# A change to a kernel

A Trainium2 kernel in raw Bass. Each change is traced through the code before it is run; then its result is given, and at the end why.

## The inputs

From the reference program:

~~~python
D_MODEL = 2048
BATCH = 1
SEQ = 128
DEPTH = 2
DEC_BATCH = 1
DEC_SEQ = 512
PAST_LEN = 128
GRID_W = 64
HEAD_DIM = 128
ATT_HEADS = 8
ATT_KV_HEADS = 2
ATT_WIDTH = ATT_HEADS * HEAD_DIM
KV_WIDTH = ATT_KV_HEADS * HEAD_DIM
CONV_WIDTH = D_MODEL // 4
GLA_HEADS = 4
GLA_DK = 64
GLA_DV = 128
GLA_KW = GLA_HEADS * GLA_DK
GLA_VW = GLA_HEADS * GLA_DV
GLA_RANK = 16
GLA_TAU = 16.0
GLA_CHUNK = 64
Q_BLOCK = 128
ROPE_THETA = 10000.0
EPS = 1e-6
MIX_WIDTH = ATT_WIDTH + CONV_WIDTH + GLA_VW
PROJ_SIZES = (ATT_WIDTH, KV_WIDTH, KV_WIDTH, ATT_WIDTH,
              CONV_WIDTH, CONV_WIDTH, CONV_WIDTH, CONV_WIDTH,
              GLA_KW, GLA_KW, GLA_VW, GLA_VW, 2 * GLA_RANK)
SPLIT_POINTS = tuple(int(s) for s in np.cumsum(PROJ_SIZES)[:-1])
IN_WIDTH = sum(PROJ_SIZES)
kernel_name = "hybrid_diffusion_prefix_trunk_step"
_drawn_inputs = setup_inputs
def setup_inputs(seed: int = 0) -> dict:
    key = jax.random.key(seed)
    ks = jax.random.split(key, 20)
    f32 = jnp.float32
    nrm = lambda k, s: jax.random.normal(k, s, f32)
    return {
        "x_prompt": nrm(ks[0], (BATCH, SEQ, D_MODEL)),
        "x_sample": nrm(ks[1], (DEC_BATCH, DEC_SEQ, D_MODEL)),
        "cache_k": nrm(ks[2], (DEC_BATCH, DEPTH, PAST_LEN, ATT_KV_HEADS, HEAD_DIM)),
        "cache_v": nrm(ks[3], (DEC_BATCH, DEPTH, PAST_LEN, ATT_KV_HEADS, HEAD_DIM)),
        "state_gla": 0.5 * nrm(ks[4], (DEC_BATCH, DEPTH, 2, GLA_HEADS, GLA_DK, GLA_DV)),
        "c": nrm(ks[5], (DEC_BATCH, D_MODEL)),
        "c_ctx": nrm(ks[6], (D_MODEL,)),
        "w_mod": 0.5 * nrm(ks[7], (DEPTH, D_MODEL, 3 * D_MODEL)) * D_MODEL ** -0.5,
        "b_mod": 0.01 * nrm(ks[8], (DEPTH, 3 * D_MODEL)),
        "norm_w": 1.0 + 0.02 * nrm(ks[9], (DEPTH, D_MODEL)),
        "w_in": nrm(ks[10], (DEPTH, D_MODEL, IN_WIDTH)) * D_MODEL ** -0.5,
        "q_norm_w": 1.0 + 0.02 * nrm(ks[11], (DEPTH, HEAD_DIM)),
        "k_norm_w": 1.0 + 0.02 * nrm(ks[12], (DEPTH, HEAD_DIM)),
        "conv_w": nrm(ks[13], (DEPTH, 3, CONV_WIDTH)) * 3 ** -0.5,
        "gla_a_up": nrm(ks[14], (DEPTH, 2, GLA_RANK, GLA_KW)) * GLA_RANK ** -0.5,
        "gla_a_bias": 0.1 * nrm(ks[15], (DEPTH, 2, GLA_KW)),
        "gla_norm_w": 1.0 + 0.02 * nrm(ks[16], (DEPTH, GLA_DV)),
        "w_out": nrm(ks[17], (DEPTH, MIX_WIDTH, D_MODEL)) * MIX_WIDTH ** -0.5,
        "final_norm_w": 1.0 + 0.02 * nrm(ks[18], (D_MODEL,)),
    }
def setup_inputs(seed=0):
    import zlib
    import numpy as np
    out = dict(_drawn_inputs(seed))
    spreads = {}
    factors = {'cache_k': 8.0,
     'cache_v': 8.0,
     'state_gla': 8.0,
     'q_norm_w': 8.0,
     'k_norm_w': 8.516,
     'gla_norm_w': 8.0,
     'final_norm_w': 8.019}
    for name, (base, spread) in spreads.items():
        noise = np.random.default_rng([zlib.crc32(name.encode()), seed]).standard_normal(out[name].shape)
        drawn = base * np.exp(spread * noise) if base else spread * noise
        out[name] = __import__('jax').numpy.asarray(drawn.astype(out[name].dtype))
    for name, factor in factors.items():
        out[name] = (out[name] * factor).astype(out[name].dtype)
    return out
~~~

## The kernel

This version passes the check below. Parts that the changes do not touch are left out, as marked.

~~~python
from contextlib import ExitStack
import numpy as np
import concourse.bass as bass
from concourse import mybir
F32 = mybir.dt.float32
F32R = mybir.dt.float32r
ALU = mybir.AluOpType
ACT = mybir.ActivationFunctionType
AX = mybir.AxisListType
P = 128
SEQ, DEC, PAST = 128, 512, 128
TOK = DEC + SEQ
TT = TOK // P
DEPTH = 2
D = 2048
KT = D // P
# ... lines 17 to 27 left out
EPS = 1e-6
ATT_W, KV_W, CONV_W, GKW, GVW = HEADS * HD, KVH * HD, D // 4, GLA_H * DK, GLA_H * DV
# ... lines 30 to 37 left out
CHUNK_K = 2
CHUNKS = KT // CHUNK_K
FRONT_CHUNKS = CHUNKS * len(FRONT)
RING = 4
# ... lines 42 to 48 left out
assert HEADS == HALF_K
MOD_T = 3 * KT
MOD_N = 512
MOD_CHUNKS = 2 * D // MOD_N
BLOCKS = KT // (MOD_N // P)
BLOCK_K = MOD_N // P
BLOCK_C = BLOCK_K // CHUNK_K
# ... lines 56 to 63 stand in the diff
    return MOD_STEP if l + 1 < DEPTH else GATE_STEP
MOD_SPAN = FRONT_CHUNKS - CHUNKS
def quarters_at(chunk):
    j = chunk - CHUNKS
# ... lines 68 to 73 left out
def halves_before(chunk):
    due = [CHUNKS - RING if h < 2 else QUARTER_CHUNK[2 * (h - 2) + 1] + RING + 1 for h in range(2 * UNITS)]
# ... lines 76 to 111 left out
def backbone(nc, io):
    with ExitStack() as ctx:
        def sb(name, shape, dtype=F32, stack=ctx):
            return stack.enter_context(nc.sbuf_tensor(name, shape, dtype))
        s = {name: ctx.enter_context(nc.semaphore(name)) for name in NAMES}
        proj_dram = nc.dram_tensor("proj_scratch", [T_LR + 1, P, TOK], F32)
        x_dram = nc.dram_tensor("x_scratch", [P, KT, TOK], F32)
        ident = sb("ident", [P, P])
        rotate = sb("rotate", [P, P])
        ones = sb("ones", [P, P])
# ... lines 122 to 130 left out
        x_sq, x_var, x_tmp, x_r0, x_rs = (sb(n, [P, TT]) for n in ("x_sqs", "x_var", "x_tmp", "x_r0", "x_rs"))
        xf = sb("xf", [P, KT, TOK])
# ... lines 133 to 137 left out
        rstd = sb("rstd", [P, TOK])
        r_a = sb("r_a", [P, TOK])
        r_b = sb("r_b", [P, TOK])
        with ExitStack() as proj_space:
# ... lines 142 to 166 left out
            with ExitStack() as first_x:
                x_hat = ps_("x_hat", [P, KT, TOK], F32, first_x)
# ... lines 169 to 176 left out
            kraw, kn, ksq, vraw = (xf[:, HEADS + 4 + i, :] for i in range(4))
# ... lines 178 to 183 left out
            t1, t2 = ps_("t1", [P, DEC]), ps_("t2", [P, DEC])
            qr = ps_("qr", [P, DEC])
# ... lines 186 to 189 left out
        xt = [r_a, r_b]
        prompt_cols, prompt_rows = r_a[:, 0:GROUP_N].rearrange("p (a t) -> p a t", t=SEQ), r_b[:, 0:GROUP_N]
        with ExitStack() as ends:
            xtok = sb("xtok", [P, TT, D], F32, ends)
            with ExitStack() as last:
                ytok = sb("ytok", [P, TT, D], F32, last)
        mod_rows = [sq_sum[:, 0:MOD_N], r_b[:, 0:MOD_N]]
        psP = [ctx.enter_context(nc.psum_tensor(f"psP{i}", [P, 1024], F32)) for i in range(2)]
        psT = ctx.enter_context(nc.psum_tensor("psT", [P, 1024], F32))
        psO = ctx.enter_context(nc.psum_tensor("psO", [P, 1024], F32))
        FIRST, SECOND = HEADS, HEADS + OUT_PAIRS
        per_layer = HEADS + 2 * OUT_PAIRS
        latent_ps = [psP[m // 2][:, m % 2 * 512:m % 2 * 512 + DEC] for m in range(GROUP_T)]
        prompt_ps, turned_ps, sums_ps = psT[:, 0:GROUP_N], psT[:, 512:512 + GROUP_N], psO
        def ring(pair, n):
# ... lines 205 to 210 stand in the diff
            return psT if f in (1, 3, 7) else psO
        def arrive(eng):
            eng.drain().then_inc(s["phase_over"], 1)
# ... lines 214 to 217 left out
        def _(sp):
            for name, dst in (("ident", ident[:]), ("rotate", rotate[:])):
# ... lines 220 to 223 left out
            for i in range(TT):
                src = io["x_sample"][0, i * P:(i + 1) * P, :] if i < TT - 1 else io["x_prompt"][0]
                sp.dma_start(xtok[:, i, :], src).then_inc(s["x_in"], 16)
# ... lines 227 to 232 left out
            def mod_block(t):
                for q in range(4):
                    sp.wait_ge(s[f"wmod_used{q}"], t + SEED)
                    sp.dma_start(wmod[q][:], wm[:, q * KT // 4:(q + 1) * KT // 4, mod_at(t) * P:mod_at(t) * P + MOD_N])\
                        .then_inc(s[f"wmod_in{q}"], 16)
            def front_chunk(l, n):
                at = n + l * FRONT_CHUNKS
                first, k = FRONT[n // CHUNKS][0], n % CHUNKS * CHUNK_K
                if n < RING:
                    sp.wait_ge(s[f"split{n // 2}"], l * per_layer + SEED)
                else:
# ... lines 244 to 254 stand in the diff
                part = slice(hf * KT // 2, (hf + 1) * KT // 2)
                sp.wait_ge(s[("mod_half", "mod_acc")[hf]], u + l * UNITS + SEED)
                sp.dma_start(mraw[hf][:, :, 0:GATE_STEP * P], own[:, part, u * (GATE_STEP * P) + 2 * D:(u + 1) * (GATE_STEP * P) + 2 * D])\
# ... lines 258 to 262 left out
            for l in range(DEPTH):
                occ = l * per_layer
                w_in = io["w_in"][l].rearrange("(k p) n -> p k n", p=P)
                if l > 0:
# ... lines 267 to 282 stand in the diff
                sp.dma_start(raw[0][:, :, 0:LR_W], w_in[:, :, T_LR * P:T_LR * P + LR_W]).then_inc(s["lr_in"], 16)
                sp.wait_ge(s["lr_split"], 2 * l + 2)
                weight_pair(w_in, T_CH, 0, occ)
                def group_in(g):
                    kv = g + l * KVH
                    sp.wait_ge(s["k_normed"], kv + SEED)
                    sp.dma_start(kraw[:], proj_dram[g + T_AK]).then_inc(s["k_in"], 16)
                    sp.wait_ge(s["kv_turned"], kv + SEED)
# ... lines 291 to 297 stand in the diff
                for h in range(HEADS):
                    hd = h + l * HEADS
                    sp.wait_ge(s["q_sq"], hd + SEED)
# ... lines 301 to 314 left out
                def old_x(j, i):
                    sp.dma_start(old[j % 2][:], x_dram[:, bass.ds(i * 2 + j % 2, 1), :].rearrange("p a t -> p (a t)"))\
# ... lines 317 to 377 left out
            for q in range(4):
                part = slice(q * D // 4, (q + 1) * D // 4)
                sp.wait_ge(s["x_taken"], KT + (q + 1) * KT // 4)
# ... lines 381 to 385 left out
        def _(pe):
            def spread(out, lhsT, rhs, start=True, stop=True):
                pe.matmul(out[:, 0:512], lhsT, rhs[:, 0:512], start=start, stop=stop)
                return pe.matmul(out[:, 512:TOK], lhsT, rhs[:, 512:TOK], start=start, stop=stop)
            pe.wait_ge(s["ones_set"], 1)
            pe.wait_ge(s["consts_in"], 16 * 5)
            pe.transpose(psO[:, 512:512 + 3 * KT], head_rows[:], ident[0:3 * KT, 0:3 * KT]).then_inc(s["rows_turned"], 1)
            def mod_quarter(t, q):
                if q == 0 and t >= 2:
                    pe.wait_ge(s["mod_row"], t - 1)
# ... lines 396 to 400 left out
            def mod_turn(t):
                pe.wait_ge(s["mod_row"], t + 1)
                pe.wait_ge(s["mod_taken"], t + SEED)
                for j in range(BLOCK_K):
                    mm = pe.matmul(mod_back[:, 2 * j:2 * j + 2], mod_rows[t % 2][:, j * P:(j + 1) * P], fold[:, 0:2],
                                   start=True, stop=True)
                mm.then_inc(s["mod_turned"], 1)
            pe.wait_ge(s["rows_in"], 16 * 7 * DEPTH)
            for l in range(DEPTH):
                pe.transpose(psP[l][:, 0:ROWS], rows[l][0:ROWS, :], ident[0:ROWS, 0:ROWS]).then_inc(s["rows_turned"], 1)
# ... lines 411 to 414 left out
            for k in range(KT):
                if k >= 2:
                    pe.wait_ge(s["x_taken"], k - 1)
                for i in range(TT):
                    mm = pe.transpose(psP[k % 2][:, i * P:(i + 1) * P], xtok[:, i, k * P:(k + 1) * P], ident[:])
                mm.then_inc(s["embed_turned"], 1)
# ... lines 421 to 431 stand in the diff
                n = 3 * first
                for k in range(first, last):
# ... lines 434 to 442 left out
            def front_piece(l, n, m):
                g, c = l * len(FRONT) + n // CHUNKS, n % CHUNKS
                whole, rest = ring(high, n), ring(low, n)
                if m == 0:
                    pe.wait_ge(s["chunk_split"], n + l * FRONT_CHUNKS + 1)
                    if n < CHUNKS:
                        pe.wait_ge(s["x_split"], KT * l + (c + 1) * CHUNK_K + SEED)
                if m < GROUP_T:
                    if c == 0 and n > 0:
                        pe.wait_ge(s["latent_taken"], (g - 1) * GROUP_T + m + 1)
                    cols = slice(m * P, (m + 1) * P)
                    for kk in range(CHUNK_K):
                        k = c * CHUNK_K + kk
                        for w, x in ((whole, x_high), (whole, x_low), (rest, x_high)):
                            mm = pe.matmul(latent_ps[m], w[:, kk, cols], x[:, k, 0:DEC],
                                           start=(k == 0 and w is whole and x is x_high), stop=(k == KT - 1 and w is rest))
                    if c == CHUNKS - 1:
# ... lines 460 to 469 left out
            def block_piece(n):
                front_piece(0, n // PIECES, n % PIECES)
# ... lines 472 to 504 left out
            def mod_sums(l, u):
                pe.wait_ge(s["mod_acc"], u + l * UNITS + 1 + SEED)
                pe.wait_ge(s["mod_taken"], u + l * UNITS + MOD_CHUNKS + SEED)
                for n in range(mod_step(l)):
                    for v in range(2):
                        mm = pe.matmul(sums_ps[:, 2 * n + v:2 * n + v + 1], macc[u % 2][:, v, n * P:(n + 1) * P],
                                       ones[:, 0:1], start=True, stop=True)
                mm.then_inc(s["mod_summed"], 1)
            for l in range(DEPTH):
                occ = l * per_layer
                if l > 0:
# ... lines 516 to 522 stand in the diff
                            mod_quarter(t, q)
                            if t % 2 == 1 and q == 0:
                                mod_turn(t - 1)
# ... lines 526 to 533 stand in the diff
                for n in range(FRONT_CHUNKS):
                    if l > 0 or n >= CHUNKS:
                        for m in range(PIECES):
                            front_piece(l, n, m)
                    if n >= CHUNKS and n % CHUNKS == 1:
                        turn_prompt(l * len(FRONT) + n // CHUNKS - 1)
# ... lines 540 to 547 left out
                for g in range(KVH):
# ... lines 549 to 552 left out
                    spread(psO, ones[:], ksq).then_inc(s["k_stat"], 1)
# ... lines 554 to 556 left out
                    pe.matmul(psO[:, 0:DEC], rotate[:], kn[:, 0:DEC], start=True, stop=True).then_inc(s["k_rot"], 1)
# ... lines 558 to 614 left out
                with pe.Fori(0, PAIRS) as pr:
# ... lines 616 to 629 left out
                    for z in range(2):
                        spread(psP[z], aup[:, z, :], lr).then_inc(s["g_logit"], 1)
# ... lines 632 to 686 left out
                    for hh in range(2):
                        pe.wait_ge(s["g_osq"], gp * 2 + hh + 1)
                        pe.wait_ge(s["g_ovar"], gp * 2 + hh + SEED)
                        spread(psT, ones[:], stage[hh]).then_inc(s["g_ostat"], 1)
# ... lines 691 to 700 left out
            spread(psO, ones[:], sq_sum).then_inc(s["stat_summed"], 1)
            for k in range(KT):
                pe.wait_ge(s["y_scaled"], k + 1)
                if k >= 2:
                    pe.wait_ge(s["x_taken"], KT + k - 1)
                for i in range(TT):
                    mm = pe.transpose(psP[k % 2][:, i * P:(i + 1) * P], xf[:, k, i * P:(i + 1) * P], ident[:])
                mm.then_inc(s["embed_turned"], 1)
        @block.scalar
        def _(act):
            act.wait_ge(s["rows_turned"], 1)
            act.activation(head[:], psO[:, 512:512 + 3 * KT], ACT.Copy).then_inc(s["head_ready"], 1)
# ... lines 713 to 715 left out
            def ln_exp(src, tmp, out, ready, n, exp_sem):
                act.wait_ge(s[ready], n + (SEED if ready in SEEDED else 0))
                act.activation(tmp, src, ACT.Ln).then_inc(s[exp_sem], 1)
                act.wait_ge(s[exp_sem], 2 * n - 1)
                act.activation(out, tmp, ACT.Exp, scale=-0.5).then_inc(s[exp_sem], 1)
            def mod_row(t):
                act.wait_ge(s["wmod_used3"], t + 1 + SEED)
                if t >= 2:
                    act.wait_ge(s["mod_turned"], t - 1)
                act.activation(mod_rows[t % 2], mod_ps[t % 2], ACT.Copy).then_inc(s["mod_row"], 1)
            def mod_take(t):
                act.wait_ge(s["mod_turned"], t + 1)
                act.activation(mod_raw[:, 0, mod_at(t):mod_at(t) + BLOCK_K, :].rearrange("p a b -> p (a b)"), mod_back,
                               ACT.Copy).then_inc(s["mod_taken"], 1)
            for l in range(DEPTH):
                for at, src in (
# ... lines 732 to 737 left out
                    act.dma_start(rows[l][at:at + src.shape[0], :], src).then_inc(s["rows_in"], 16)
            for l in range(DEPTH):
                act.wait_ge(s["rows_turned"], l + 2)
                act.activation(vecs[:, l, :], psP[l][:, 0:ROWS], ACT.Copy).then_inc(s["vecs_ready"], 1)
            act.wait_ge(s["x_in"], 16 * TT)
            for i in range(TT):
                act.activation(ytok[:, i, :], xtok[:, i, :], ACT.Square, accum_out=x_sq[:, i:i + 1]).then_inc(s["x_squared"], 1)
            ln_exp(x_var[:], x_tmp[:], x_r0[:], "stat_var", 1, "stat_exp")
            for l in range(DEPTH):
# ... lines 747 to 750 left out
                def cast_chunk(n):
                    at = n + l * FRONT_CHUNKS
                    act.wait_ge(s[f"chunk_in{n % RING}"], 16 * (at // RING + 1))
                    if n >= RING:
                        act.wait_ge(s["chunk_done"], at - RING + 1)
                    act.activation(ring(high, n), ring(raw, n), ACT.Copy).then_inc(s["chunk_cast"], 1)
                def take_group(g):
                    first, gate = FRONT[g]
                    n = l * len(FRONT) + g
                    for m in range(GROUP_T):
# ... lines 761 to 763 left out
                        act.activation(stage[m % 2][:, 0:DEC], latent_ps[m], ACT.Silu if gate else ACT.Copy)\
                            .then_inc(s["latent_taken"], 1)
                        act.wait_ge(s["latent_taken"], tile + 1)
                        act.dma_start(proj_dram[first + m][:, 0:DEC], stage[m % 2][:, 0:DEC])\
                            .then_inc(s[f"stored{m % 2}"], 16)
                    act.wait_ge(s["chunk_done"], (n + 1) * CHUNKS)
                    act.wait_ge(s["prompt_turned"], n)
                    act.activation(prompt_rows, prompt_ps, ACT.Silu if gate else ACT.Copy).then_inc(s["prompt_taken"], 1)
                def store_prompt(g):
# ... lines 773 to 775 left out
                    act.activation(r_a[:, 0:GROUP_N], turned_ps, ACT.Copy).then_inc(s["prompt_back"], 1)
                    act.wait_ge(s["prompt_back"], n + 1)
                    act.dma_start(proj_dram[first:first + GROUP_T].rearrange("a p t -> p a t")[:, :, DEC:TOK], prompt_cols)\
                        .then_inc(s["prompt_stored"], 16)
                def mod_sums_take(u):
# ... lines 781 to 783 left out
                    if l + 1 < DEPTH:
                        m = act.activation(mod_raw[:, l + 1, u * NEXT_STEP:(u + 1) * NEXT_STEP, :]
# ... lines 786 to 801 stand in the diff
                            act.wait_ge(s[f"scaled{slot}"], k // 2 + 1)
                            if k >= 2:
                                act.wait_ge(s["x_split"], k - 1 + SEED)
                            for v, part in ((0, slice(0, DEC)), (1, slice(DEC, TOK))):
# ... lines 806 to 814 stand in the diff
                    act.wait_ge(s["mod_ready"], 2 * l + BLOCKS)
                for k in range(KT) if l > 0 else ():
                    slot = k % 2
                    act.wait_ge(s[f"scaled{slot}"], k // 2 + l * KT // 2 + 1)
                    if slot == 1:
                        act.wait_ge(s["x_split"], k - 1 + l * KT + SEED)
                    for v, part in ((0, slice(0, DEC)), (1, slice(DEC, TOK))):
                        act.activation(stage[slot][:, part], xt[slot][:, part], ACT.Identity, bias=mod[:, k, v:v + 1],
                                       scale=mod_a[:, k, v:v + 1]).then_inc(s[f"shifted{slot}"], 1)
                    if k >= CAST_FROM and k % 2 == 0:
                        cast_chunk(RING + (k - CAST_FROM) // 2)
                act.wait_ge(s["x_split"], KT * (l + 1) + SEED)
                for n in range(RING + (KT - CAST_FROM) // 2, FRONT_CHUNKS + RING):
                    if n < FRONT_CHUNKS:
                        cast_chunk(n)
                    if n > CHUNKS and n % CHUNKS == RING - 2:
                        take_group(n // CHUNKS - 1)
                    if n > CHUNKS and n % CHUNKS == RING + 1 and n < FRONT_CHUNKS:
                        store_prompt(n // CHUNKS - 1)
# ... lines 834 to 842 left out
                for g in range(KVH):
# ... lines 844 to 849 left out
                    if g == 0:
                        act.wait_ge(s["lr_done"], 2 * l + 1)
                        act.activation(stage[0][0:LR_W, :], psP[0][0:LR_W, AT:AT + TOK], ACT.Copy).then_inc(s["lr_done"], 1)
# ... lines 853 to 856 left out
                    act.activation(newk[:], psT[:, 0:P], ACT.Copy).then_inc(s["kv_ready"], 1)
                    act.activation(keys[:, DEC:KEYS], psT[:, P:2 * P], ACT.Copy).then_inc(s["kv_ready"], 1)
# ... lines 859 to 868 left out
                    with act.Fori(0, GROUP) as h:
# ... lines 870 to 882 left out
                        def take(i):
# ... lines 884 to 888 left out
                            else:
                                act.activation(probs_p[:], psT[:, 0:P], ACT.Copy).then_inc(s["pt_copied"], 1)
                        def take_tile(slot):
# ... lines 892 to 894 left out
                            act.activation(stage[slot][:], psP[0][:, AT:AT + TOK], ACT.Copy).then_inc(s[f"taken{slot}"], 1)
# ... lines 896 to 915 left out
                with act.Fori(0, PAIRS) as pr:
# ... lines 917 to 951 left out
                    for hh in range(2):
                        act.wait_ge(s["g_o"], gp * 2 + hh + 1)
                        act.activation(stage[hh][:], psP[hh][:, 0:TOK], ACT.Square).then_inc(s["g_osq"], 1)
# ... lines 955 to 964 left out
                with act.Fori(0, HALF_K) as k:
                    act.activation(operand_high[:, bass.ds(k, 1), :], xf[:, bass.ds(k + HALF_K, 1), :], ACT.Copy)\
                        .then_inc(s["mix_high"], 1)
                with act.Fori(0, OUT_PAIRS) as i:
                    for slot in range(2):
                        act.wait_ge(s[f"taken{slot}"], i + occ + SECOND + 1 + SEED)
                        act.wait_ge(s["x_acc"], i * 2 + (slot + l * (KT + 1)) + SEED)
                        act.activation(xt[slot][:], xf[:, bass.ds(i * 2 + slot, 1), :].rearrange("p a b -> p (a b)"),
                                       ACT.Square).then_inc(s["x_sq"], 1)
                act.wait_ge(s["g_saved"], 32 * PAIRS * (l + 1) + SEED)
            fence(act, FENCES * DEPTH)
            ln_exp(r_a[:], rstd[:], r_b[:], "stat_var", DEPTH + 1, "stat_exp")
            for k in range(KT):
                act.wait_ge(s["embed_turned"], KT + k + 1)
                act.activation(ytok[:, :, k * P:(k + 1) * P], psP[k % 2][:, 0:TOK].rearrange("p (a b) -> p a b", b=P),
                               ACT.Copy).then_inc(s["x_taken"], 1)
        @block.vector
        def _(dve):
            dve.memset(ones[:], 1.0).then_inc(s["ones_set"], 1)
            for part in mod_ps:
# ... lines 985 to 993 stand in the diff
                dve.wait_ge(s[step_sem], base + 1)
# ... lines 995 to 1016 stand in the diff
                dve.tensor_copy(high[slot][:], raw[slot][:]).then_inc(s[f"high{slot}"], 1)
                dve.wait_ge(s[f"high{slot}"], i + whole + 1)
                dve.tensor_tensor(low[slot][:], raw[slot][:], high[slot][:].bitcast(F32), ALU.subtract)\
                    .then_inc(s[f"split{slot}"], 1)
            def split_quarter(slot, quarter, n, quarters):
# ... lines 1022 to 1024 left out
                part = slice(quarter * KT // 4, (quarter + 1) * KT // 4)
# ... lines 1026 to 1030 left out
            def split_half(j, n, whole):
                slot, part = j % 2, slice(j // 2 % 2 * HALF_K, (j // 2 % 2 + 1) * HALF_K)
# ... lines 1033 to 1038 left out
            def mix_low(at):
                with dve.Fori(0, HALF_K) as k:
                    dve.wait_ge(s["mix_high"], k + (at + 1))
                    dve.tensor_tensor(operand_low[:, bass.ds(k, 1), :], xf[:, bass.ds(k + at % KT, 1), :],
# ... lines 1043 to 1085 left out
            for l in range(DEPTH):
# ... lines 1087 to 1090 left out
                def chunk_low(n):
                    dve.wait_ge(s["chunk_cast"], n + l * FRONT_CHUNKS + 1)
                    dve.tensor_tensor(ring(low, n), ring(raw, n), ring(high, n).bitcast(F32), ALU.subtract)\
                        .then_inc(s["chunk_split"], 1)
                def mod_sum(parts, count, first, width):
                    for part in parts:
                        dve.tensor_tensor(mod[:, part], mod_raw[:, l, part], vecs[:, l, R_BMOD:R_BMOD + MOD_T][:, part]
                                          .unsqueeze(2).to_broadcast([P, part.stop - part.start, 2]), ALU.add)\
                            .then_inc(s["mod_added"], 1)
                    dve.wait_ge(s["mod_added"], count)
                    dve.scalar_tensor_tensor(mod_a[:, first:first + width], mod[:, KT + first:KT + first + width, :], 1.0,
                                             vecs[:, l, R_NORM + first:R_NORM + first + width].unsqueeze(2)
                                             .to_broadcast([P, width, 2]), ALU.add, ALU.mult).then_inc(s["mod_ready"], 1)
                if l > 0:
                    dve.wait_ge(s["mod_taken"], MOD_CHUNKS + l * UNITS + SEED)
                    mod_sum([slice(0, 2 * KT)], 2 * BLOCKS + l, 0, KT)
                    norm_factor(psO, l)
                def scale_even(i):
                    dve.tensor_tensor(xt[0][:], xf[:, i * 2, :], rstd[:], ALU.mult).then_inc(s["scaled0"], 1)
                def split_x(slot, i):
                    k = i * 2 + slot
                    dve.wait_ge(s[f"shifted{slot}"], i * 2 + l * KT + 2)
                    dve.tensor_copy(x_high[:, k, :], stage[slot][:]).then_inc(s[f"x_high{slot}"], 1)
                    dve.wait_ge(s[f"x_high{slot}"], i + l * KT // 2 + 1 + SEED)
# ... lines 1115 to 1136 stand in the diff
                        chunk_low(n)
                for i in range(KT // 2) if l > 0 else ():
                    split_x(0, i)
# ... lines 1140 to 1142 left out
                    if i < RING - 2:
                        chunk_low(i + 2)
                    if 2 * i >= CAST_FROM:
                        chunk_low(RING + i - CAST_FROM // 2)
                for n in range(RING + (KT - CAST_FROM) // 2, FRONT_CHUNKS):
                    chunk_low(n)
# ... lines 1149 to 1151 left out
                dve.wait_ge(s["chunk_done"], (l + 1) * FRONT_CHUNKS)
                dve.tensor_copy(high[0][:, :, 0:LR_W], raw[0][:, :, 0:LR_W]).then_inc(s["lr_split"], 1)
                dve.wait_ge(s["lr_split"], 2 * l + 1)
# ... lines 1155 to 1161 stand in the diff
                    dve.wait_ge(s["k_stat"], kv + 1 + SEED)
                    dve.tensor_scalar(r_a[:], psO[:, 0:TOK], 1.0 / HD, EPS, ALU.mult, ALU.add).then_inc(s["k_var"], 1)
                    refine(rstd[:], r_a[:], r_b[:], ksq[:], "k_exp", kv + 1, "k_n", kv * 3).then_inc(s["k_n"], 1)
                    dve.wait_ge(s["k_n"], kv * 3 + 3)
                    dve.wait_ge(s["kv_turned"], kv + SEED)
                    dve.scalar_tensor_tensor(kn[:], kraw[:], vecs[:, l, R_K:R_K + 1], rstd[:], ALU.mult, ALU.mult)\
# ... lines 1168 to 1173 left out
                    dve.tensor_tensor(t2[:], psO[:, 0:DEC], sin[:], ALU.mult).then_inc(s["k_r"], 1)
                    dve.wait_ge(s["k_normed"], kv + 1 + SEED)
                    dve.tensor_tensor(t1[:], kn[:, 0:DEC], cos[:], ALU.mult).then_inc(s["k_r"], 1)
                    dve.tensor_copy(keys[:, KEYS:], kn[:, DEC:TOK]).then_inc(s["k_r"], 1)
                    dve.wait_ge(s["k_r"], kv * 3 + 3)
                    dve.tensor_tensor(keys[:, 0:DEC], t1[:], t2[:], ALU.add).then_inc(s["k_roped"], 1)
                    with dve.Fori(0, GROUP) as h:
# ... lines 1181 to 1185 left out
                        dve.tensor_tensor(t1[:], qw[:, 0:DEC], cos[:], ALU.mult).then_inc(s["q_r"], 1)
                        split_quarter(1, 0, n, hd)
                        dve.wait_ge(s["q_rot"], hd + 1 + SEED)
                        dve.tensor_tensor(t2[:], psO[:, 0:DEC], sin[:], ALU.mult).then_inc(s["q_r"], 1)
# ... lines 1190 to 1192 left out
                        dve.tensor_tensor(qr[:], t1[:], t2[:], ALU.add).then_inc(s["q_roped"], 1)
                        split_quarter(1, 1, n, hd)
                        refine(inv[:], qv[:], qa[:], mx_[:], "q_exp", hd + 1, "q_n", hd * 4).then_inc(s["q_n"], 1)
# ... lines 1196 to 1223 left out
                        dve.tensor_tensor(xf[:, bass.ds(g * GROUP + h, 1), :].rearrange("p a b -> p (a b)"),
                                          psO[:, 0:TOK], ag[:], ALU.mult).then_inc(s["gated"], 1)
                fence(dve, FENCES * l + 2)
                dve.memset(aup[:], 0.0).then_inc(s["aup_clear"], 1)
                dve.wait_ge(s["mod_taken"], MOD_CHUNKS + (l + 1) * UNITS + SEED)
                dve.tensor_tensor(mod[:, 2 * KT:], mod_raw[:, l, 2 * KT:], vecs[:, l, R_BMOD + 2 * KT:R_BMOD + MOD_T]
                                  .unsqueeze(2).to_broadcast([P, KT, 2]), ALU.add).then_inc(s["mod_ready"], 1)
                mix_low(l * KT)
                dve.wait_ge(s["mod_ready"], 2 * l + 1 + BLOCKS)
                with dve.Fori(0, PAIRS) as pr:
# ... lines 1234 to 1295 left out
                    for i in range(TT):
# ... lines 1297 to 1301 left out
                        dve.tensor_tensor(att_s[:, i], att_m[:, :, 0], att_m[:, :, 1], ALU.add).then_inc(s["g_summed"], 1)
# ... lines 1303 to 1322 left out
                    def spread_taken(hh):
                        dve.wait_ge(s["g_ostat"], gp * 2 + hh + 1)
                        dve.tensor_scalar(r_a[:], psT[:, 0:TOK], 1.0 / DV, EPS, ALU.mult, ALU.add).then_inc(s["g_ovar"], 1)
                    spread_taken(0)
                    for hh in range(2):
                        n = gp * 2 + hh
                        refine(rstd[:], r_a[:], r_b[:], sq_sum[:], "g_oexp", n + 1, "g_on", n * 4).then_inc(s["g_on"], 1)
# ... lines 1330 to 1335 left out
                        dve.tensor_tensor(xf[:, bass.ds(pr * 2 + (KT - GLA_H + hh), 1), :].rearrange("p a b -> p (a b)"),
# ... lines 1337 to 1342 left out
                def finish(i, last=False):
                    for f in range(4):
# ... lines 1345 to 1347 left out
                        add_product(lambda part: xf[:, bass.ds(i * 4 + f, 1), part].rearrange("p a b -> p (a b)"),
                                    psP[f % 2], f, i * 4 + f, i * 2 + (f // 2 + occ + SECOND),
# ... lines 1350 to 1354 left out
            norm_factor(psO, DEPTH)
            for k in range(KT):
                dve.scalar_tensor_tensor(xf[:, k, :], xf[:, k, :], head[:, 2 * KT + k:2 * KT + k + 1], rstd[:],
                                         ALU.mult, ALU.mult).then_inc(s["y_scaled"], 1)
        @block.gpsimd
        def _(pool):
# ... lines 1361 to 1372 stand in the diff
                    pool.wait_ge(s["x_high1"], i + l * KT // 2 + SEED)
                    pool.tensor_tensor(xt[1][:], xf[:, i * 2 + 1, :], rstd[:], ALU.mult).then_inc(s["scaled1"], 1)
# ... lines 1375 to 1381 stand in the diff
                    pool.wait_ge(s["conv_in"], n * 48 + 48)
                    for at, part in ((1, slice(0, DEC)), (2 + DEC, slice(DEC, TOK))):
                        pool.tensor_tensor(cu[:, at:at + part.stop - part.start], cin[:, 2, part], cin[:, 0, part], ALU.mult)\
# ... lines 1385 to 1396 left out
                    pool.tensor_tensor(ct[0][:], ct[0][:], ct[1][:], ALU.add).then_inc(s["conv_sum"], 1)
# ... lines 1398 to 1400 left out
                    pool.tensor_tensor(ct[0][:], ct[0][:], ct[1][:], ALU.add).then_inc(s["conv_sum"], 1)
                    pool.wait_ge(s["conv_sum"], n * 5 + 5)
                    for at, part in ((0, slice(0, DEC)), (1 + DEC, slice(DEC, TOK))):
                        pool.tensor_tensor(xf[:, bass.ds(j + HEADS, 1), part].rearrange("p a b -> p (a b)"),
# ... lines 1405 to 1409 left out
                with pool.Fori(0, OUT_PAIRS) as i:
                    for slot in range(2):
                        n = i * 2 + (l * KT + slot)
                        pool.wait_ge(s["x_sq"], n + 1)
                        pool.wait_ge(s["x_acc"], n + l + 1 + SEED)
                        pool.tensor_tensor(sq_sum[:], sq_sum[:], xt[slot][:], ALU.add).then_inc(s["x_acc"], 1)
# ... lines 1416 to 1443 left out
def kernel(**inputs):
# ... lines 1445 to 1450 left out
    for name, a in given.items():
        arrays[f"in_{name}_dram"] = a
        io[name] = nc.dram_tensor(f"in_{name}_dram", a.shape, mybir.dt.from_np(a.dtype), kind="ExternalInput").ap()
    for name, shape in _OUTS.items():
        io[name] = nc.dram_tensor(f"out_{name}_dram", shape, F32, kind="ExternalOutput").ap()
# ... lines 1456 to 1458 left out
~~~

## The check

Each version is built for the chip and then run in the instruction-level simulator with its race detector on. The run must end, and the outputs must be finite and agree with the reference within bounds. A version can fail by a data race, a semaphore race, a deadlock, NaN or inf, wrong values, a read of memory that it has not written, or a refusal by the build. The simulator fills memory that was never written with NaN and refuses most reads of bytes that still belong to an earlier tile.

## Change 1, to the kernel above

~~~diff
--- before.py
+++ after.py
@@ -56,8 +56,11 @@
 def mod_at(t):
     return (KT if t % 2 == 0 else 0) + t // 2 * BLOCK_K
 PIECES = GROUP_T + 1
-PIECES_AFTER = [0, 1, 1, 2, 1, 2, 1, 2]
-assert sum(PIECES_AFTER) == BLOCK_C * PIECES and len(PIECES_AFTER) == 8
+PIECES_AFTER, PIECES_LAST = [0, 1, 1, 1, 1, 1, 1, 0], 4
+assert sum(PIECES_AFTER) + PIECES_LAST == BLOCK_C * PIECES and len(PIECES_AFTER) == 8
+SAVES = 8
+SAVE_K = KT // SAVES
+SAVE_AT = {CHUNKS + RING + 2 * i: i for i in range(SAVES)}
 GATE_STEP, NEXT_STEP = KT // UNITS, 2 * KT // UNITS
 MOD_STEP = GATE_STEP + NEXT_STEP
 def mod_step(l):
@@ -205,6 +208,7 @@
             at = n % RING
             return pair[at // 2][:, at % 2 * KT // 2:(at % 2 + 1) * KT // 2, :].rearrange("p a b -> p (a b)")\
                 .rearrange("p (k n) -> p k n", n=GROUP_N)
+        rs_ps = [psT[:, 0:512], psO[:, 512 + 2 * P:512 + 3 * P]]
         mod_ps, mod_back = [psT[:, 512:512 + MOD_N], psO[:, 0:MOD_N]], psO[:, 512:512 + 2 * BLOCK_K]
         block = ctx.enter_context(nc.Block())
         def fill_place(f):
@@ -244,11 +248,9 @@
                     sp.wait_ge(s["chunk_split"], at - RING + 1)
                 sp.dma_start(ring(raw, n), io["w_in"][l].rearrange("(k p) n -> p k n", p=P)
                              [:, k:k + CHUNK_K, first * P:first * P + GROUP_N]).then_inc(s[f"chunk_in{n % RING}"], 16)
-            mod_block(0)
-            for t in range(1, MOD_CHUNKS):
-                for n in {1: (0, 1), 2: (2, 3), 4: (4, 5), 6: (6, 7)}.get(t, ()):
-                    front_chunk(0, n)
+            for t in range(MOD_CHUNKS):
                 mod_block(t)
+                front_chunk(0, t)
             def mod_weights(l, h):
                 own = io["w_mod"][l].rearrange("(k p) n -> p k n", p=P)
                 u, hf = h // 2, h % 2
@@ -267,16 +269,16 @@
                     for n in range(RING):
                         front_chunk(l, n)
                     sp.wait_ge(s["phase_over"], 4 * (FENCES * l))
-                    sp.dma_start(x_dram[:], xf[:]).then_inc(s["x_saved"], 16)
                 else:
+                    sp.wait_ge(s["x_taken"], KT)
                     for q in range(4):
                         sp.wait_ge(s[f"wmod_used{q}"], MOD_CHUNKS + SEED)
                 for n in range(RING, FRONT_CHUNKS):
                     for h in halves_before(n):
                         mod_weights(l, h)
-                    if l == 0 and n == CHUNKS + RING:
-                        sp.wait_ge(s["x_taken"], KT)
-                        sp.dma_start(x_dram[:], xf[:]).then_inc(s["x_saved"], 16)
+                    if n in SAVE_AT:
+                        part = slice(SAVE_AT[n] * SAVE_K, (SAVE_AT[n] + 1) * SAVE_K)
+                        sp.dma_start(x_dram[:, part], xf[:, part]).then_inc(s["x_saved"], 16)
                     if l > 0 or n >= CHUNKS:
                         front_chunk(l, n)
                 sp.wait_ge(s["chunk_split"], (l + 1) * FRONT_CHUNKS)
@@ -291,7 +293,7 @@
                     sp.dma_start(vraw[:], proj_dram[g + T_AV]).then_inc(s["v_in"], 16)
                     sp.dma_start(ck[:], io["cache_k"][0, l, :, g, :]).then_inc(s["ck_in"], 16)
                 sp.wait_ge(s["phase_over"], 4 * (FENCES * l + 1))
-                sp.wait_ge(s["x_saved"], 16 * (l + 1))
+                sp.wait_ge(s["x_saved"], 16 * SAVES * (l + 1))
                 group_in(0)
                 sp.dma_start(cos[:], io["cos"]).then_inc(s["tables_in"], 16)
                 sp.dma_start(sin[:], io["sin"]).then_inc(s["tables_in"], 16)
@@ -421,11 +423,12 @@
                 if k % 4 == 3:
                     mod_quarter(0, k // 4)
             pe.wait_ge(s["x_squared"], 2 * TT)
-            pe.wait_ge(s["x_taken"], KT)
-            spread(psP[0], ones[:], r_a).then_inc(s["stat_summed"], 1)
-            mod_turn(0)
+            pe.matmul(rs_ps[0], ones[:], r_a[:, 0:DEC], start=True, stop=True)
+            pe.matmul(rs_ps[1], ones[:], r_a[:, DEC:TOK], start=True, stop=True).then_inc(s["stat_summed"], 1)
             for q in range(4):
                 mod_quarter(1, q)
+                if q == 0:
+                    mod_turn(0)
             mod_turn(1)
             def project(slot, operand=None, done=0, first=0, last=KT):
                 out = psP[slot]
@@ -516,7 +519,8 @@
                     fence(pe, FENCES * l)
                     spread(psO, ones[:], sq_sum).then_inc(s["stat_summed"], 1)
                 else:
-                    pe.wait_ge(s["x_squared"], 2 * TT + 1)
+                    pe.wait_ge(s["x_taken"], KT)
+                    pe.wait_ge(s["x_squared"], 2 * TT + 2)
                     piece = 0
                     for t in range(2, MOD_CHUNKS):
                         for q in range(4):
@@ -526,8 +530,11 @@
                             for _ in range(PIECES_AFTER[t % 2 * 4 + q]):
                                 block_piece(piece)
                                 piece += 1
-                            if t % 2 == 1 and q == 3:
-                                mod_turn(t)
+                        if t % 2 == 1:
+                            mod_turn(t)
+                            for _ in range(PIECES_LAST):
+                                block_piece(piece)
+                                piece += 1
                     while piece < CHUNKS * PIECES:
                         block_piece(piece)
                         piece += 1
@@ -786,16 +793,11 @@
                                            .rearrange("p a b -> p (a b)"), sums_ps[:, 2 * GATE_STEP:2 * MOD_STEP], ACT.Copy)
                     m.then_inc(s["mod_taken"], 1)
                 if l == 0:
-                    mod_row(0)
-                    for n in range(BLOCK_C):
-                        cast_chunk(n)
-                    mod_take(0)
                     for j in range(BLOCKS):
-                        if j > 0:
-                            mod_row(2 * j)
-                            mod_take(2 * j)
-                        mod_row(2 * j + 1)
-                        mod_take(2 * j + 1)
+                        for t in (2 * j, 2 * j + 1):
+                            mod_row(t)
+                            cast_chunk(t)
+                            mod_take(t)
                         act.wait_ge(s["mod_ready"], j + 1)
                         for k in range(j * BLOCK_K, (j + 1) * BLOCK_K):
                             slot = k % 2
@@ -806,9 +808,6 @@
                                 act.activation(stage[slot][:, part], x_hat[:, k, part], ACT.Identity,
                                                bias=mod[:, k, v:v + 1], scale=mod_a[:, k, v:v + 1])\
                                     .then_inc(s[f"shifted{slot}"], 1)
-                        if j + 1 < BLOCKS:
-                            for n in range(BLOCK_C * (j + 1), BLOCK_C * (j + 2)):
-                                cast_chunk(n)
                 else:
                     for n in range(RING):
                         cast_chunk(n)
@@ -985,9 +984,6 @@
                 dve.memset(part, 0.0).then_inc(s["ones_set"], 1)
             dve.wait_ge(s["consts_in"], 16 * 5)
             dve.tensor_reduce(fold[:], ident[:].rearrange("p (a b) -> p b a", a=4), AX.X, ALU.add).then_inc(s["ones_set"], 1)
-            for k in range(KT):
-                dve.wait_ge(s["embed_turned"], k + 1)
-                dve.tensor_copy(xf[:, k, :], psP[k % 2][:, 0:TOK]).then_inc(s["x_taken"], 1)
             def refine(out, v, r0, tmp, exp_sem, n, step_sem, base, scale=None):
                 dve.wait_ge(s[exp_sem], 2 * n)
                 dve.scalar_tensor_tensor(tmp, r0, -0.5, r0, ALU.mult, ALU.mult).then_inc(s[step_sem], 1)
@@ -995,22 +991,28 @@
                 dve.tensor_tensor(tmp, tmp, v, ALU.mult).then_inc(s[step_sem], 1)
                 dve.wait_ge(s[step_sem], base + 2)
                 return dve.scalar_tensor_tensor(out, tmp, 1.5, r0, ALU.add, ALU.mult)
+            for k in range(KT):
+                dve.wait_ge(s["embed_turned"], k + 1)
+                dve.tensor_copy(xf[:, k, :], psP[k % 2][:, 0:TOK]).then_inc(s["x_taken"], 1)
+                if k == KT // 2 - 1:
+                    dve.wait_ge(s["x_squared"], TT)
+                    dve.tensor_scalar(x_var[:], x_sq[:], 1.0 / D, EPS, ALU.mult, ALU.add).then_inc(s["stat_var"], 1)
+                if k == KT - 3:
+                    refine(x_rs[:], x_var[:], x_r0[:], x_tmp[:], "stat_exp", 1, "stat_rs", 0).then_inc(s["stat_rs"], 1)
+                    dve.wait_ge(s["stat_rs"], 3)
+                    for i in range(TT):
+                        dve.tensor_scalar(r_a[:, i * P:(i + 1) * P], ident[:], x_rs[:, i:i + 1], None, ALU.mult)\
+                            .then_inc(s["x_squared"], 1)
             def norm_factor(stat, n):
                 dve.wait_ge(s["stat_summed"], n + 1)
                 dve.tensor_scalar(r_a[:], stat[:, 0:TOK], 1.0 / D, EPS, ALU.mult, ALU.add).then_inc(s["stat_var"], 1)
                 refine(rstd[:], r_a[:], r_b[:], sq_sum[:], "stat_exp", n + 1, "stat_rs", 3 * n)\
                     .then_inc(s["stat_rs"], 1)
                 dve.wait_ge(s["stat_rs"], 3 * n + 3)
-            dve.wait_ge(s["x_squared"], TT)
-            dve.tensor_scalar(x_var[:], x_sq[:], 1.0 / D, EPS, ALU.mult, ALU.add).then_inc(s["stat_var"], 1)
-            refine(x_rs[:], x_var[:], x_r0[:], x_tmp[:], "stat_exp", 1, "stat_rs", 0).then_inc(s["stat_rs"], 1)
-            dve.wait_ge(s["stat_rs"], 3)
-            for i in range(TT):
-                dve.tensor_scalar(r_a[:, i * P:(i + 1) * P], ident[:], x_rs[:, i:i + 1], None, ALU.mult)\
-                    .then_inc(s["x_squared"], 1)
             dve.wait_ge(s["stat_summed"], 1)
-            dve.tensor_copy(rstd[:], psP[0][:, 0:TOK]).then_inc(s["x_squared"], 1)
-            dve.wait_ge(s["x_squared"], 2 * TT + 1)
+            for part, src in zip((slice(0, DEC), slice(DEC, TOK)), rs_ps):
+                dve.tensor_copy(rstd[:, part], src).then_inc(s["x_squared"], 1)
+            dve.wait_ge(s["x_squared"], 2 * TT + 2)
             def split(slot, i, occ, whole):
                 dve.wait_ge(s[f"raw_in{slot}"], (i + occ) * 16 + 16)
                 dve.wait_ge(s[f"tile_done{slot}"], i + occ + SEED)
@@ -1115,22 +1117,23 @@
                     dve.tensor_tensor(x_low[:, k, :], stage[slot][:], x_high[:, k, :].bitcast(F32),
                                       ALU.subtract).then_inc(s["x_split"], 1)
                 if l == 0:
+                    def scale_block(j):
+                        for k in range(j * BLOCK_K, (j + 1) * BLOCK_K):
+                            dve.tensor_tensor(x_hat[:, k, :], xf[:, k, :], rstd[:], ALU.mult).then_inc(s[f"scaled{k % 2}"], 1)
                     dve.wait_ge(s["vecs_ready"], DEPTH)
-                    for i in range(KT // 2):
-                        dve.tensor_tensor(x_hat[:, 2 * i, :], xf[:, 2 * i, :], rstd[:], ALU.mult)\
-                            .then_inc(s["scaled0"], 1)
-                        if i == 2:
-                            for n in range(BLOCK_C):
-                                chunk_low(n)
+                    scale_block(0)
+                    chunk_low(0)
                     for j in range(BLOCKS):
                         dve.wait_ge(s["mod_taken"], 2 * j + 2 + SEED)
                         mod_sum([slice(j * BLOCK_K, (j + 1) * BLOCK_K), slice(KT + j * BLOCK_K, KT + (j + 1) * BLOCK_K)],
                                 2 * j + 2, j * BLOCK_K, BLOCK_K)
                         for k in range(j * BLOCK_K, (j + 1) * BLOCK_K):
                             split_x(k % 2, k // 2)
+                            if k % BLOCK_K == 1:
+                                chunk_low(BLOCK_C * j + 1)
                         if j + 1 < BLOCKS:
-                            for n in range(BLOCK_C * (j + 1), BLOCK_C * (j + 2)):
-                                chunk_low(n)
+                            scale_block(j + 1)
+                            chunk_low(BLOCK_C * (j + 1))
                 else:
                     scale_even(0)
                     for n in range(2):
@@ -1155,7 +1158,7 @@
                 dve.tensor_tensor(low[0][:, :, 0:LR_W], raw[0][:, :, 0:LR_W], high[0][:, :, 0:LR_W].bitcast(F32),
                                   ALU.subtract).then_inc(s["lr_split"], 1)
                 fence(dve, FENCES * l + 1)
-                dve.wait_ge(s["x_saved"], 16 * (l + 1))
+                dve.wait_ge(s["x_saved"], 16 * SAVES * (l + 1))
                 for g in range(KVH):
                     kv = g + l * KVH
                     hd0 = g * GROUP + l * HEADS
@@ -1361,12 +1364,7 @@
             for name in SEEDED:
                 pool.sem_inc(s[name], SEED)
             for l in range(DEPTH):
-                if l == 0:
-                    pool.wait_ge(s["x_squared"], 2 * TT + 1)
-                    for i in range(KT // 2):
-                        pool.tensor_tensor(x_hat[:, 2 * i + 1, :], xf[:, 2 * i + 1, :], rstd[:], ALU.mult)\
-                            .then_inc(s["scaled1"], 1)
-                else:
+                if l > 0:
                     fence(pool, FENCES * l)
                     pool.wait_ge(s["stat_rs"], 3 * l + 3)
                 for i in range(KT // 2) if l > 0 else ():
@@ -1375,7 +1373,7 @@
                 fence(pool, FENCES * l + 1)
                 fence(pool, FENCES * l + 2)
                 pool.memset(cu[:], 0.0).then_inc(s["conv_clear"], 1)
-                pool.wait_ge(s["x_saved"], 16 * (l + 1))
+                pool.wait_ge(s["x_saved"], 16 * SAVES * (l + 1))
                 with pool.Fori(0, CONV_T) as j:
                     n = j + l * CONV_T
                     pool.wait_ge(s["conv_clear"], l + 1)
~~~

### Trace

**Step 1. The diff, hunk by hunk.**
- Constants: `PIECES_AFTER` is now `[0,1,1,1,1,1,1,0]`, with `PIECES_LAST = 4`, `SAVES = 8` and `SAVE_AT`.
- `rs_ps`: two views, `psT[:, 0:512]` and `psO[:, 768:896]`.
- SP: `mod_block(t)` then `front_chunk(0, t)`; the `x_dram` save is cut into eight DMAs on `x_saved`; the waits become `16 * SAVES * (l + 1)`.
- PE: the rstd broadcast goes to `rs_ps`; `mod_turn(0)` follows `mod_quarter(1, 0)`; waits on `x_taken` and `x_squared` (12) move; the piece schedule changes.
- ACT: `mod_row(t)`, `cast_chunk(t)`, `mod_take(t)` for each t.
- DVE: statistics move inside the embed copies; `rstd` is copied in two parts; `scale_block` writes all of `x_hat`; the `chunk_low` order changes.
- Pool: its half of the layer 0 scaling goes.

**Step 2. Do the piece counts close?** `mod_at` and `latent_ps` imply `GROUP_T` = 4 and `PIECES` = 5, and `BLOCK_C` = 2. The list sums to 6, plus 4 is 10 = 2*5. For t=2 the pieces are 0, 1, 2; for t=3 they are 3, 4, 5, then `mod_turn(3)`, then 6 to 9. Three such pairs give 30, and the `while` runs to 40. The assert holds.

**Step 3. Can the layer 0 ring deadlock?** First trip: ACT casts chunks 0 and 1 after rows 0 and 1. DVE runs `scale_block(0)`, `chunk_low(0)`, waits `mod_taken` 2, splits k=0,1, then runs `chunk_low(1)`. Piece 0 needs `chunk_split` 1 and `x_split` 2, both reached without PE's t=2 pieces.

Middle: `chunk_low(2)` needs `cast_chunk(2)`, which follows `mod_row(2)`, which needs `wmod_used3` 3, that is `mod_quarter(2, 3)`. Before that PE issues only pieces 0 and 1 of chunk 0. Piece 5 (chunk 1) needs `chunk_split` 2 and `x_split` 4, met by block j=0. `mod_turn(3)` needs `mod_row` 4 and `mod_taken` 3, which ACT reaches from quarter (3,3) and `mod_turn(2)`.

Last: `cast_chunk(4)` needs `chunk_done` 1 (piece 4, t=3). `cast_chunk(7)` needs `chunk_done` 4 (piece 19, issued before t=6). SP's `front_chunk(0, 6)` needs `chunk_split` 3 before `mod_block(7)`, and `chunk_low(2)` depends on neither. No cycle appears. DVE's chunks are 0; 1,2; 3,4; 5,6; 7, so each occurs once.

**Step 4. Do the eight saves all issue, and is `xf` stable?** `SAVE_AT` runs from 12 to 26. `FRONT` is left out, but attention's q, k, v and gate tiles alone are 20, five groups of four. If they all belong to the front, `FRONT_CHUNKS` is at least 40. In layer 0 SP first waits `x_taken` KT. In layer 1 it first waits the fence. Printed writers that reuse `xf` regions (`group_in`, the DVE head code, Pool's convolution) wait for the full 128*(l+1). The full total is what is waited for, so partial counts decide nothing.

**Step 5. Does the moved statistics code block the embed loop?** At k=7 DVE waits `x_squared` 5. ACT's squares need only `x_in` and the vector rows. At k=13 it waits `stat_exp` 2, supplied by `ln_exp` after `stat_var` 1. PE's transpose of k=15 needs `x_taken` 14, incremented by the copy of k=13 before the refine. `refine` is defined above its first use. The counts are 5 from ACT, 5 from DVE, then 2, matching PE's waits at 10 and 12.

**Step 6. Are Pool's removed instructions covered?** `scale_block` gives eight increments each to `scaled0` and `scaled1`, the totals that layer 1's `k // 2 + l * KT // 2 + 1` expects. Pool's layer 1 increments come after a fence. DVE reads `rstd` after waiting `x_squared` 12. All the operands are SBUF fp32, legal on that engine.

**Step 7. Which PSUM banks do the new broadcasts use?** A bank holds 512 fp32. `rs_ps[0]` is psT's first bank. `mod_ps[0]` is psT's second, `mod_ps[1]` psO's first. `rs_ps[1]`, columns 768:896, lies in psO's second bank; `mod_back`, columns 512:520, lies in that same bank. No bytes overlap, but the Trainium skill's PSUM page says that two engines must be kept apart by bank and quadrant, not by address, and that a TensorE write against a VectorE read at disjoint columns collides.

For `rs_ps[0]`, the next writer is the prompt piece into `prompt_ps`. It follows PE's `pe.wait_ge(s["x_squared"], 2 * TT + 2)`, which closes that bank.

**Step 8. Is DVE's read of `rs_ps[1]` ordered before `mod_turn(0)` writes `mod_back`?** DVE waits `stat_summed` 1, copies 512 columns of `rs_ps[0]`, then 128 of `rs_ps[1]`, incrementing `x_squared` to 12. PE, once it has issued the broadcast, runs `mod_quarter(1, 0)` and then `mod_turn(0)`.

`mod_turn(0)` waits `mod_row` >= 1 and `mod_taken` >= SEED. The second is met by the seed. The first comes from ACT's `mod_row(0)`, which waits only `wmod_used3` of block 0, raised by PE itself. The `mod_quarter` lines shown add no wait for t=1; the rest are left out, but a quarter's natural inputs are weights from SP, and `mod_block(1)` waits only `wmod_used`. PE's wait for `x_squared` 12 comes after `mod_turn(1)`, too late. ACT's opening lines of the layer are also left out.

So the printed lines give no path from DVE's copy to PE's write. Before the change the broadcast was in psP[0], so `mod_turn(0)` shared no bank with it.

**Step 9. Can they meet in time?** DVE raises `x_squared` to 10 at k=13, then still has the copies of k=14 and k=15, each 640 fp32 columns from PSUM, then 512 columns, and only then reads `rs_ps[1]`. By the VectorE cycle table that is roughly 0.8 + 0.8 + 0.65 µs. In that span PE issues two broadcast matmuls and one quarter of block 1, whose weights could be requested as early as quarter (0,0) finished. The margin is about a microsecond either way, and no semaphore enforces it. `mod_row(0)` may delay PE, but does not wait for DVE.

**Step 10. Do the has_written bits suffer?** `mod_turn(0)` uses `start=True`, clearing bits over psO's second bank. `rs_ps[1]` is a finished one-matmul group, so no data change follows. Values therefore look right.

**Step 11. Weighing.** The ring order, the save counts, the scaling and the statistics all close on printed lines or on the tile count. What stays open is psO's second bank: DVE reading columns 768:896 while PE may write columns 512:520, with no ordering wait shown. The forecast is a PSUM bank conflict reported as a data race. The doubt is that the bytes are disjoint and the timing might separate the accesses.

Verdict before the run: it fails with a data race (chance of passing: 37 in 100).

### Result

The version failed with a data race.

~~~text
PsumBankConflict: PSUM bank conflict (core 0): DVE READ(psO) and the earlier PE WRITE(psO) both use PSUM bank 7, partitions 0-31, and nothing orders them: the earlier instruction is PE instruction #109 and engine DVE is only synchronized with PE instructions through #101.
Prior Instruction I-1222 :  PE Matmult out=[dt.float32@psO_set+518:[[1024, 128], [1, 2]]] in=[dt.float32@fold_set:[[32, 128], [1, 2]], dt.float32@sq_sum_set+384:[[640, 128], [1, 128]]] start_tensor_calc=True stop_tensor_calc=True tile_size=(128, 128) tile_position=(0, 0)  update:S[mod_turned]++1
Current Instruction I-11676 : DVE TensorCopy out=[dt.float32@rstd_set+512:[[640, 128], [1, 128]]] in=[dt.float32@psO_set+768:[[1024, 128], [1, 128]]]  update:S[x_squared]++1
~~~

## Trying a fix

Step 8 found it: the DVE copy of `psO` columns 768:896 is unordered with `mod_turn(0)`'s PE write at 518, both in bank 7. PE can wait for that copy's `x_squared` increment first.

~~~diff
--- before.py
+++ after.py
@@ -429,4 +429,5 @@
                 mod_quarter(1, q)
                 if q == 0:
+                    pe.wait_ge(s["x_squared"], 2 * TT + 2)
                     mod_turn(0)
             mod_turn(1)
~~~

The count of 12 includes both DVE copies, so every `mod_turn` write follows the last read of `rs_ps`. DVE needs only `stat_summed` 1 between the broadcast and those copies, and PE raises it before the new wait, so no cycle appears. The later wait for 12 becomes redundant but harmless. The remaining risk is a second fault, hidden so far, in the reordered ring, the eight saves or the left-out lines. Chance of passing: 83 in 100.

The patched version passed the check.

The pass confirms that the wait for 12 before `mod_turn(0)` cures the fault in the simulator; the patched version was not run on a chip. It gives up the overlap of DVE's two `rstd` copies with `mod_turn(0)` and the rest of block 1. "DVE needs only `stat_summed` 1" is too strong: DVE may still wait for `embed_turned` 15 and 16, both raised by PE before the broadcast.

## Why change 1 failed

The deciding rule is on the Trainium skill's PSUM page: accesses by two engines must be ordered by bank and quadrant, not only by bytes. Before the change the broadcast lay in `psP[0]`, so `mod_turn(0)` shared no bank with it.

On a chip, an overlap would raise `PSUM_COLLISION` and could corrupt `rstd`. Whether they overlap there was not run.

The trace in hindsight. The forecast was right. Step 8 decided it, on step 7's placing of both views in psO's second bank.

Step 1 is loose in one place: PE's wait on `x_squared` did not move, only its count rose from 11 to 12; the wait on `x_taken` is the one that moved. Recounted and holding: the pieces of step 2, the `x_squared` counts of step 5, the `SAVE_AT` range of step 4 and the bank offsets of step 7.

The result settles the doubt in steps 9 and 11: disjoint bytes and possible timing did not save it, since the checker asks for an order.

Step 4's size of `FRONT_CHUNKS` rested on left-out lines, and so did step 8's view of `mod_quarter` and of ACT's opening lines. Step 9's margin of about a microsecond was a guess. The patched version passed, so no second fault showed behind the first.

To carry over. When a change moves a PSUM result into a bank that another buffer already uses, check that waits order every access to it against every other engine's access, read or write, anywhere in that bank and quadrant, even at disjoint columns.
